# A change to a kernel

A Trainium2 kernel in raw Bass. Each change is traced through the code before it is run; then its result is given, and at the end why.

## The inputs

From the reference program:

~~~python
D_MODEL = 2048
BATCH = 1
SEQ = 256
DEPTH = 1
HEAD_DIM = 64
ATTN_WIDTH = D_MODEL // 2
N_Q_HEADS = ATTN_WIDTH // HEAD_DIM
N_KV_HEADS = N_Q_HEADS // 4
GQA_GROUP = N_Q_HEADS // N_KV_HEADS
N_BRANCH = 3
CMP_LEN = 32
CMP_STRIDE = 16
CMP_OVERLAP = CMP_LEN // CMP_STRIDE
SLC_LEN = 64
SLC_TOPK = 16
WINDOW = 512
Q_BLOCK = 64
CONV_CHANNELS = D_MODEL - ATTN_WIDTH
CONV_TAPS = 31
D_MIX = ATTN_WIDTH + CONV_CHANNELS
D_FF = ((8 * D_MODEL // 3 + 255) // 256) * 256
FFN_CONV_TAPS = 3
N_BUCKETS = 32
MAX_DISTANCE = 128
NORM_EPS = 1e-6
NEG_INF = -1e30
Q_COLS = ATTN_WIDTH
KV_COLS = N_BRANCH * 2 * N_KV_HEADS * HEAD_DIM
GATE_COLS = N_BRANCH * N_Q_HEADS
CONV_IN_COLS = 2 * CONV_CHANNELS
IN_COLS = Q_COLS + KV_COLS + GATE_COLS + CONV_IN_COLS
CHUNK = 64
Q_BLOCK_2 = 128
EPS = 1e-6
NEG_INF_2 = -1e30
MLA_HEADS = 16
MLA_Q_RANK = 768
MLA_KV_RANK = 512
MLA_NOPE = 128
MLA_ROPE = 64
MLA_V = 128
MLA_QK = MLA_NOPE + MLA_ROPE
ROPE_THETA = 10000.0
DIFF_HEADS = 8
def setup_inputs(seed=0):
    out = dict(first_inputs(seed))
    for name, value in second_inputs(seed + 1).items():
        if name != "x":
            out[name + "_2"] = value
    return out
def setup_inputs(seed=0):
    import zlib
    import numpy as np
    out = dict(_drawn_inputs(seed))
    spreads = {}
    factors = {'mix_norm_g': 3.949,
     'conv_b': 4.287,
     'conv_ln_g': 4.081,
     'conv_ln_b': 8.0,
     'ffn_norm_g': 3.248,
     'ffn_conv_b': 6.289,
     'attn_norm_g_2': 3.416,
     'b_gate_2': 21.687,
     'q_norm_g_2': 8.0,
     'kv_norm_g_2': 8.0,
     'lambda_k2_2': 4.734,
     'diff_norm_g_2': 24.047,
     'ffn_norm_g_2': 11.922,
     'final_norm_g_2': 21.855}
    for name, (base, spread) in spreads.items():
        noise = np.random.default_rng([zlib.crc32(name.encode()), seed]).standard_normal(out[name].shape)
        drawn = base * np.exp(spread * noise) if base else spread * noise
        out[name] = __import__('jax').numpy.asarray(drawn.astype(out[name].dtype))
    for name, factor in factors.items():
        out[name] = (out[name] * factor).astype(out[name].dtype)
    return out
~~~

## The kernel

This version passes the check below. Parts that the changes do not touch are left out, as marked.

~~~python
import math
from contextlib import ExitStack
import numpy as np
import concourse.bass as bass
from concourse import mybir
T = 256
D = 2048
P = 128
KT = D // P
QB = T // P
HD = 64
NQ, NKV = 16, 4
# ... lines 13 to 56 left out
CST = {}
# ... lines 58 to 65 left out
PHASES = [("conv", 32, 1, 16), ("kv", 24, 1, 12), ("gates", 2, 1, 1), ("q", 16, 1, 8), ("w_out_conv", 16, 1, 16),
# ... lines 67 to 105 left out
    before = sum(transfers(ph, k) for k in range(j + 1) if slot_of(ph, k)[0] == s)
# ... lines 107 to 155 left out
def program(nc, A, cst_d, out):
# ... lines 157 to 161 left out
    with ctx:
# ... lines 163 to 185 left out
        banks = ctx.enter_context(nc.psum_tensor("banks", [P, 8, 512], f32))
        bias_d = nc.dram_tensor("bias_by_distance", (NQ, 3 * P), f32, kind="Internal").ap()
        def c_(name, rows=P, a=0, b=None):
            lo, hi = CST[name]
            return cst[0:rows, lo + a:hi if b is None else lo + b]
# ... lines 191 to 225 left out
        S = [spare(800 * a, 800) for a in range(3)]
# ... lines 227 to 308 left out
        unit_used = sem("unit_used")
        chunk_out = sem("chunk_out")
# ... lines 311 to 330 left out
        def _(sp):
# ... lines 332 to 363 left out
            for t in range(CT):
                for u in range(4):
# ... lines 366 to 373 left out
                    if t >= CT - 3:
                        n = (4 * t + u) % 8 // 2 if t < CT - 1 else u
                        half, kv = n // 2, n % 2
                        lo, hi_ = half * HD, (half + 1) * HD
                        if t == CT - 1:
                            sp.dma_start(w2[lo:hi_, kv, :], A["cmp_w2"][0, kv]).then_inc(loaded["cmp"], 16)
                        elif u % 2 == 0:
                            sp.dma_start((w1k, w1v)[kv][lo:hi_], A["cmp_w1"][0, kv].rearrange("(l d) j -> d l j", d=HD)).then_inc(loaded["cmp"], 16)
# ... lines 382 to 395 left out
            for n in range(KT):
                halves("w_out_conv", 0, n, w_o, CT, CT, n * P, P)
# ... lines 398 to 474 left out
        def _(act):
# ... lines 476 to 591 left out
            def exps(h):
                act.wait_ge(sem("nsa_max"), h + 1)
                e, m, l = S_of(h), m_nsa[h % 3], l_nsa[h % 3]
                for j, (lo, hi_) in enumerate(NSA_SEG):
                    ins = nc.scalar.activation(e[:, lo:hi_], e[:, lo:hi_], ACT.Exp, bias=m[:, j:j + 1], scale=-1.0,
# ... lines 597 to 608 left out
            def next_hi(n):
                if n < 12:
                    hi("w_out_conv", 0, n + 4)
# ... lines 612 to 627 left out
            hi("w_out_conv", 0, 0)
            turned(0)
            hi("w_out_conv", 0, 1)
            exps(2)
            turned(1)
            hi("w_out_conv", 0, 2)
            exps(3)
            hi("w_out_conv", 0, 3)
# ... lines 636 to 756 left out
            def soft2(name, scale, i):
                for a in range(2):
                    act.wait_ge(sem(name + "_max"), 2 * i + (a + 1))
                    for b in range(QB):
                        lo, hi_ = (0, P) if b == 0 else (P, 3 * P)
                        ins = nc.scalar.activation(S2[:, a, lo:hi_], S2[:, a, lo:hi_], ACT.Exp,
# ... lines 763 to 890 left out
        def _(dve):
# ... lines 892 to 894 left out
            def lo(ph, i, j):
                s, r = slot_of(ph, j)
                n = unit_words(ph, j)
                dve.wait_ge(hi_ready, i * UPS[ph] + (U0[ph] + j + 1))
                v.tensor_tensor(w_lo[:, s, 0:n], w_raw[:, s, 0:n], w_hi[:, s, 0:n].bitcast(f32), ALU.subtract)\
                    .then_inc(lo_ready[s], 1)
            def lows(ph, i, j0, j1):
                for j in range(j0, j1):
                    lo(ph, i, j)
# ... lines 904 to 1097 left out
                if g == 1:
                    dve.wait_ge(sem("pos_turned"), 1)
                    link(v.tensor_copy(posT, banks[:, 5, 0:2 * CLEN].rearrange("p (a n) -> p a n", a=2)))
                    blocks(0)
                if g == 4:
                    hv, he = hid[:, 0, :, 0:2 * NCMP], hid[:, 1, :, 0:2 * NCMP]
                    dve.wait_ge(sem("hidden_mm"), 2)
                    v.tensor_copy(hv, banks[:, 6, 0:64].rearrange("p (a n) -> p a n", a=2)[:, :, 0:2 * NCMP]).then_inc(sem("hidden"), 1)
                if g == 5:
                    dve.wait_ge(sem("hidden_sigmoid"), 1)
                    v.tensor_tensor(hv, hv, he, ALU.mult).then_inc(sem("hidden_act"), 1)
                if g < 5:
                    taps(65 + 10 * g, 70 + 10 * g)
            taps(115, 120)
            used("gates", 0, 2)
            take(g_sb[0:NBR * NQ, :], 0, NBR * NQ)
            v_tokens(0)
            dve.wait_ge(sem("cmp_mm"), 1)
            v.tensor_copy(kcm[:, 0:2 * NCMP], banks[:, 5, 128:128 + 2 * NCMP])
            for a in range(2):
                ins = v.tensor_copy(vcm[0:NCMP, :, a * HD:(a + 1) * HD],
                                    banks[0:NCMP, 5 + a, 256:256 + 2 * HD].rearrange("p (a n) -> p a n", a=2))
            ins.then_inc(sem("cmp_kv"), 1)
            taps(120, 124)
            v.memset(small[:, 6:7], 0.0).then_inc(sem("conv_done"), 1)
            def scores(h):
                e, m = S_of(h), m_nsa[h % 3]
                late, early = banks[:, NSA_BANK[h % 3], :], banks[:, NSA_BANK[h % 3] + 1, :]
                bt = biasT[:, h // 2 // GRP * 2 * GRP + h % 2 * GRP + h // 2 % GRP, :]
                b1, c0 = bt[:, P:T], P + CLEN - 1
                dve.wait_ge(sem("nsa_scores"), h + 1)
                for j, src, b in ((4, late[:, 0:T], bt), (5, late[:, T:], bt), (1, early[:, 0:P], b1), (2, early[:, P:T], b1),
                                  (3, early[:, 256:256 + NCMP], bt[:, CLEN - 1::CSTR]),
                                  (0, early[:, 272:272 + NCMP0], bt[:, c0:c0 + CSTR * (NCMP0 - 1) + 1:CSTR])):
                    lo_, hi_ = NSA_SEG[j]
                    ins = v.tensor_tensor_reduce(e[:, lo_:hi_], src, b, -HD ** -0.5, 3e38, ALU.add, ALU.min, m[:, j:j + 1])
                ins.then_inc(sem("nsa_max"), 1)
            def weighted(h):
                e, l, c = S_of(h), l_nsa[h % 3], c_nsa[h % 3]
                head = h // 2 // GRP * 2 * GRP + h % 2 * GRP + h // 2 % GRP
                dve.wait_ge(sem("nsa_exp"), h + 1)
                link(v.reciprocal(l, l))
                three = lambda ap: ap.rearrange("p (b r) -> p b r", r=NBR)
                link(v.tensor_tensor(three(c), three(l), gtok[:, :, NBR * head:NBR * head + NBR], ALU.mult))
                for j, (lo_, hi_) in enumerate(NSA_SEG):
                    ins = v.tensor_scalar(e[:, lo_:hi_], e[:, lo_:hi_], c[:, j:j + 1], None, ALU.mult)
                ins.then_inc(sem("nsa_p"), 1)
            def take_q(g):
                used("q", 0, 4 * g + 4)
                for c in range(2):
                    take(qT[:, 2 * g + c, :], (g + 1) % 2 * 2 + c)
            dve.wait_ge(sem("conv_sum"), 1)
            link(v.tensor_scalar(nv_conv[:, 0, :], banks[:, 7, 0:T], 1.0 / CCH, None, ALU.mult))
            v.tensor_tensor(conv_y, conv_y, bcast(nv_conv[:, 0, :], CT), ALU.subtract).then_inc(sem("conv_centred"), 1)
            at.wait_for(sem("conv_centred"), 1)
            take_q(0)
            v_tokens(1)
            dve.wait_ge(sem("gates_turned"), 1)
            v.tensor_copy(gtok, banks[:, 6, 64:64 + QB * NBR * NQ].rearrange("p (b n) -> p b n", b=QB)).then_inc(sem("gates_tok"), 1)
            dve.wait_ge(sem("gates_sigmoid"), 1)
            g0 = gtok[:, 0, :].rearrange("p (h r) -> p h r", r=NBR)[:, :, 0]
            link(v.tensor_scalar(g0, g0, c_("sees"), None, ALU.mult))
            dve.wait_ge(sem("conv_sum"), 2)
            v.tensor_scalar(nv_conv[:, 0, :], banks[:, 7, T:], 1.0 / CCH, EPS, ALU.mult, ALU.add).then_inc(sem("variance"), 1)
            refine(ROOT["conv"], nv_conv)
            for t in range(CT):
                v.scalar_tensor_tensor(conv_y[:, t, :], conv_y[:, t, :], vcol("conv_ln_g", t), nv_conv[:, 2, :], ALU.mult, ALU.mult)\
                    .then_inc(sem("conv_scaled"), 1)
            lo("q", 0, 8)
            for t in range(CT):
                dve.wait_ge(sem("conv_sigmoid"), t + 1)
                v.scalar_tensor_tensor(conv_y[:, t, :], conv_y[:, t, :], vcol("conv_ln_b", t), conv_sq[:, t, :], ALU.add, ALU.mult)\
                    .then_inc(sem("conv_gated"), 1)
            lo("q", 0, 9)
            take_q(1)
            lo("q", 0, 10)
            for half in range(2):
                t = 4 * half
                dve.wait_ge(sem("conv_hi"), half + 1)
                v.tensor_tensor(yp[:, CT + t:CT + t + 4, T:], conv_y[:, t:t + 4, :], yp[:, CT + t:CT + t + 4, 0:T].bitcast(f32), ALU.subtract)\
# ... lines 1178 to 1185 stand in the diff
            weighted(1)
            lows("q", 0, 14, 16)
            lows("w_out_conv", 0, 0, 1)
            scores(2)
            scores(3)
            lows("w_out_conv", 0, 1, 2)
            weighted(2)
            take_q(3)
            lows("w_out_conv", 0, 2, 3)
            weighted(3)
            lows("w_out_conv", 0, 3, 4)
            def y_lo(n):
                dve.wait_ge(sem("nsa_hi"), n + 1)
                v.tensor_tensor(yp[:, n, T:], banks[:, 1, 0:T], yp[:, n, 0:T].bitcast(f32), ALU.subtract)\
                    .then_inc(sem("nsa_lo"), 1)
            def conv_out(n):
                used("w_out_conv", 0, n + 1)
                v.tensor_tensor(x[:, n, :], banks[:, 0 if n else 6, n % 2 * T:(n % 2 + 1) * T], x[:, n, :], ALU.add).then_inc(chunk_out, 1)
            def next_lo(n):
                if n < 12:
                    lo("w_out_conv", 0, n + 4)
                else:
                    lo("w_out", 0, n - 12)
            for n in range(NQ // 2):
                conv_out(2 * n)
                if n:
                    y_lo(n - 1)
                if 0 < n < NQ // 2 - 1:
                    scores(2 * n + 2)
                    scores(2 * n + 3)
                next_lo(2 * n)
                conv_out(2 * n + 1)
                if 0 < n < NQ // 2 - 1:
                    weighted(2 * n + 2)
                next_lo(2 * n + 1)
                if 0 < n < NQ // 2 - 1:
                    weighted(2 * n + 3)
            y_lo(NQ // 2 - 1)
            def residual(c0, b0=0):
                def run(i):
                    for c in range(c0, c0 + 2):
                        xt = tile(x, i * 4 + c)
                        link(v.tensor_tensor(xt, banks[:, b0 + c, 0:T], xt, ALU.add))
                        v.tensor_tensor(xt, banks[:, b0 + c, T:], xt, ALU.add).then_inc(chunk_out, 1)
                return run
            closing("w_out")
            spread_1()
            v.memset(ua[:, :, 0:FTAPS - 1], 0.0)
            link(v.memset(ug[:, :, 0:FTAPS - 1], 0.0))
            for p, (t0, n) in enumerate(PARTS):
                up, down, done = f"up1_{p}", f"down1_{p}", t0 // 2
                def conv_in(i, b0, buf):
                    for c in range(2):
                        take(buf[:, c, FTAPS - 1:], b0 + c)
                    scaled(buf[:, :, FTAPS - 1:], i * 4 + (C0[up] + b0 + 2 + LEAD)).then_inc(sem("conv_in"), 1)
                def conv(i, n, buf, dst, ch0):
                    at_ch = [i * 2 + (ch0 + t0 + c) for c in range(2)]
                    dve.wait_ge(sem("conv_first"), i * 2 + (2 * done + n + 1))
                    for k in range(FTAPS - 2, -1, -1):
                        for c in range(2):
                            ins = v.scalar_tensor_tensor(dst[:, c, :], buf[:, c, k:k + T],
                                                         vdyn("ffn_conv_w", at_ch[c] + k * 2 * FT), dst[:, c, :],
                                                         ALU.mult, ALU.add)
                        if k:
                            link(ins)
                    return ins
                def conv_step(i, last):
                    ph, nxt = (down, 0) if last else (up, i + 1)
                    used(up, i, 4)
                    conv_in(i, 0, ua)
                    lows(up, i, 7, 8)
                    link(conv(i, 0, ua, ca, 0))
                    lows(ph, nxt, 0, 3)
                    used(up, i, 8)
                    conv_in(i, 2, ug)
                    lows(ph, nxt, 3, 4)
                    conv(i, 1, ug, cg, FT).then_inc(sem("ffn_gate"), 1)
                    if not last:
                        lows(up, nxt, 4, 5)
                    dve.wait_ge(sem("ffn_sigmoid"), i + (done + 1))
# ... lines 1266 to 1291 left out
            for m in range(4, 32):
                lo(*(("down1_2", m // 12, m % 12) if m < 24 else lat_units[m - 24]))
# ... lines 1294 to 1329 left out
            for p in range(5):
# ... lines 1331 to 1335 left out
                if p:
                    lo(*lat_units[4 * p + 7])
                lat_low(p)
                if p < 4:
                    for m in range(4 * p + 8 if p else 10, 4 * p + 11):
                        lo(*lat_units[m])
# ... lines 1342 to 1358 left out
            for m in range(24, 26):
                lo(*lat_units[m])
# ... lines 1361 to 1377 left out
            lo(*lat_units[26])
# ... lines 1379 to 1524 left out
            for m in range(4, 41):
                lo(*(("w_out_2", m // 16, m % 16) if m < 32 else ("up2_0", 0, m - 32)))
# ... lines 1527 to 1538 left out
            for p, (t0, n) in enumerate(PARTS):
                up, down, done, nu = f"up2_{p}", f"down2_{p}", t0 // 4, n // 2
                def up_step(i, last):
# ... lines 1542 to 1544 left out
                    for b in range(QB):
# ... lines 1546 to 1548 left out
                        lo(up, i, 12 + b)
# ... lines 1550 to 1577 left out
                else:
# ... lines 1579 to 1585 left out
                    for m in range(9, 2 * n + 3):
                        if m < 2 * n:
                            lo(down, m // n, m % n)
# ... lines 1589 to 1615 left out
        def _(pe):
# ... lines 1617 to 1668 left out
            def free(ph, i, chunks):
                pe.wait_ge(chunk_out, i * CPS[ph] + (C0[ph] + chunks + LEAD))
            def gemm(ph, rhs, ktiles, operand, hooks=(), b_first=None, done=0):
                nu = UPS[ph] // 2
                ku = ktiles // nu
                def step(i, here={}, first=None):
                    for g in range(2):
                        free(ph, i, -2 + 2 * g)
# ... lines 1677 to 1744 left out
            for t in range(CT):
                free("conv", 0, 2 * t - 2)
# ... lines 1747 to 1782 left out
            for g in range(6):
                free("kv", 0, 2 * g - 2)
# ... lines 1785 to 1796 left out
            free("gates", 0, -2)
            for u in range(2):
                unit("gates", 0, u, 8 * u, 8, P, (0,), hp, KT - 1)
            pe.wait_ge(sem("hidden_act"), 1)
            for a in range(2):
                h = slice(a * HD, (a + 1) * HD)
                mm(banks[h, 5, 128:128 + 2 * NCMP], w2[h, 0, :], hid[h, 0, 0, 0:2 * NCMP], start=True, stop=True)
                for pr in range(2):
                    c = 256 + pr * HD
                    ins = mm(banks[0:NCMP, 5 + a, c:c + HD], hid[h, 0, 1, pr * NCMP:(pr + 1) * NCMP], w2[h, 1, :],
                             start=True, stop=True)
            ins.then_inc(sem("cmp_mm"), 1)
            free("kv", 0, 8)
            v_turn(1)
            def scores(n):
                pr = n // GRP
                if n:
                    pe.wait_ge(sem("nsa_pt"), 2 * n - 1)
                heads = [(slice(a * HD, (a + 1) * HD), NSA_BANK[(2 * n + a) % 3]) for a in range(2)]
                for br in range(2):
                    for r, b in heads:
                        mm(banks[:, b, br * T:(br + 1) * T], qT[r, n, P:T], kvT[r, 1 + br, 0, pr, :], start=True, stop=True)
                    for r, b in heads:
                        mm(banks[:, b + 1, br * P:(br + 1) * P], qT[r, n, 0:P], kvT[r, 1 + br, 0, pr, 0:P], start=True, stop=True)
                kc = kcm[:, pr * NCMP:(pr + 1) * NCMP]
                for r, b in heads:
                    mm(banks[:, b + 1, 256:256 + NCMP], qT[r, n, P:T], kc[r], start=True, stop=True)
                for r, b in heads:
                    mm(banks[:, b + 1, 272:272 + NCMP0], qT[r, n, 0:P], kc[r, 0:NCMP0], start=True, stop=True).then_inc(sem("nsa_scores"), 1)
            def turns(h):
                e, s = S_of(h), NSA_BANK[h % 3]
                pe.wait_ge(sem("nsa_p"), h + 1)
                for c, lo_ in enumerate((512, 0, 640, 256)):
                    turn(banks[:, s, c * P:(c + 1) * P], e[:, lo_:lo_ + P])
                for c, lo_ in enumerate((128, 384)):
                    turn(banks[:, s + 1, c * P:(c + 1) * P], e[:, lo_:lo_ + P])
                turn(banks[0:NCMP0, s + 1, 256:384], e[:, 784:784 + NCMP0])
                turn(banks[0:NCMP, s + 1, 384:512], e[:, 768:768 + NCMP]).then_inc(sem("nsa_turned"), 1)
            for g in range(4):
                free("q", 0, 2 * g - 2 if g else -1)
                for u in range(4):
                    unit("q", 0, 4 * g + u, 4 * u, 4, GC, ((g + 1) % 2 * 2, (g + 1) % 2 * 2 + 1), hp, KT - 1)
                    if (g, u) == (0, 2):
                        pe.wait_ge(sem("conv_done"), 1)
                        sums(banks[:, 7, 0:T], conv_y, CT).then_inc(sem("conv_sum"), 1)
                    if (g, u) == (1, 0):
                        pe.wait_ge(sem("conv_squares"), 1)
                        sums(banks[:, 7, T:], conv_sq, CT).then_inc(sem("conv_sum"), 1)
                    if (g, u) == (3, 0):
                        turns(0)
                    if (g, u) == (3, 1):
                        free("q", 0, 6)
                        scores(1)
                    if (g, u) == (3, 2):
                        turns(1)
                if g == 0:
                    free("gates", 0, 1)
                    pe.wait_ge(sem("v_tok"), 1)
                    pe.wait_ge(sem("cmp_kv"), 1)
                    v_turn(2)
                    for b in range(QB):
                        ins = turn(banks[:, 6, 64 + b * NBR * NQ:64 + (b + 1) * NBR * NQ], g_sb[0:NBR * NQ, b * P:(b + 1) * P], NBR * NQ)
                    ins.then_inc(sem("gates_turned"), 1)
                if g == 1:
                    pe.wait_ge(sem("v_tok"), 2)
                    pe.wait_ge(sem("cmp_kv"), 1)
                    pe.wait_ge(sem("gates_tok"), 1)
                    pe.wait_ge(sem("variance"), ROOT["conv"])
                    scores(0)
            def values(n):
                pr = n // GRP
                pe.wait_ge(sem("nsa_pt"), 2 * n + 2)
                if n:
                    pe.wait_ge(sem("nsa_lo"), n)
                for j in range(6):
                    for a in range(2):
                        r = slice(a * HD, (a + 1) * HD)
                        o, (pa, pb) = banks[r, 1, 0:T], pt_of(2 * n + a)
                        dst, vt, pt = ((o, vtm[:, 0, 0, pr, r], pa[:, 0:T]), (o, vtm[:, 1, 0, pr, r], pa[:, T:2 * T]),
                                       (o[:, P:T], vtm[:, 0, 1, pr, r], pb[:, 0:P]), (o[:, P:T], vtm[:, 1, 1, pr, r], pb[:, P:T]),
                                       (o[:, 0:P], vcm[0:NCMP0, pr, r], pb[0:NCMP0, 256:384]),
                                       (o[:, P:T], vcm[0:NCMP, pr, r], pb[0:NCMP, 384:512]))[j]
                        ins = mm(dst, vt, pt, start=j == 0, stop=j == 5, skip_group_check=True)
# ... lines 1880 to 1886 stand in the diff
            conv_unit(0)
            turns(2)
            free("q", 0, 8)
            conv_unit(1)
            values(0)
            conv_unit(2, 0, CT // 2)
            for n in range(1, NQ // 2):
                if n > 1:
                    turns(2 * n)
                conv_unit(2 * n, CT // 2, CT)
                if n < NQ // 2 - 1:
                    scores(n + 1)
                turns(2 * n + 1)
                conv_unit(2 * n + 1)
                values(n)
                if n < NQ // 2 - 1:
                    conv_unit(2 * n + 2, 0, CT // 2)
            gemm("w_out", yp, CT, lambda u: (sem("nsa_lo"), 4 * u + 4), [{}], 6)
            def x_by_token(q):
                free("up1_0", 0, 0)
                if q:
                    pe.wait_ge(sem("x_by_token"), QB * q)
                for b in range(QB):
                    for j in range(4):
                        ins = turn(banks[:, (4, 7)[b], j * P:(j + 1) * P], x[:, 4 * q + j, b * P:(b + 1) * P])
                ins.then_inc(sem("x_token_turned"), 1)
            def h_turn(k, c):
                if k == 3:
                    pe.wait_ge(sem("x_gained"), 2 * c + 2)
                else:
                    pe.wait_ge(chunk_out, C0["w_out_2"] + 2 * c + 2 + LEAD)
                if c:
                    pe.wait_ge(sem("gained_lo"), KT * NTH[k] + 4 * c)
                for t in range(4 * c, 4 * c + 4):
                    for b in range(QB):
                        ins = turn(banks[:, 4 + t % 4 // 2, t % 2 * T + b * P:t % 2 * T + (b + 1) * P], x[:, t, b * P:(b + 1) * P])
                ins.then_inc(sem("h_turned"), 1)
            for p, (t0, n) in enumerate(PARTS):
                down, nu = f"down1_{p}", n // 2
                gemm(f"up1_{p}", hp, KT, normed(1), [{(0, 2): stats, (1, 0): lambda: spread(0)},
                                                     {(0, 3): lambda: x_by_token(0), (1, 2): lambda: x_by_token(1)},
                                                     {(0, 3): lambda: x_by_token(2), (1, 2): lambda: x_by_token(3)}] if p == 0 else [])
                if p < 2:
                    with pe.Fori(0, STEPS[down]) as i:
                        for g in range(2):
                            free(down, i, -2 + 2 * g)
                            for u in range(nu):
                                wide(down, i, nu * g + u, 2 * u, 2, yp, n - 1, 2 * g, (sem("mid"), t0 // 2 + u + 1))
                else:
                    pe.wait_ge(sem("x_by_token"), QB * 4)
                    for c in range(4):
                        free(down, c // 2, -2 + c % 2 * 2)
                        for u in range(nu):
                            if u == 3 and c:
                                h_turn(3, c - 1)
                            wide(down, c // 2, nu * (c % 2) + u, 2 * u, 2, yp, n - 1, c % 2 * 2, (sem("mid"), t0 // 2 + u + 1))
            for j, (g, u) in enumerate(LATE):
                if u == 0:
                    free("latent", 0, -2 + 2 * g)
                if j == 3:
                    h_turn(3, 3)
                if j == 7:
                    spread(1)
                unit("latent", 0, j, 4 * u, 4, GC, (2 * g, 2 * g + 1), hp, KT - 1, normed(3)(u))
            gemm("latent", hp, KT, normed(3), (), None, 1)
            free("latent_last", 0, -2)
            for u in range(4):
                unit("latent_last", 0, u, 4 * u, 4, GC, (0, 1), hp, KT - 1)
            mm(banks[:, 6, T:T + 2], ones, small[:, 8:10], start=True, stop=True).then_inc(sem("lambda_mm"), 1)
            free("latent_last", 0, 0)
            for u in range(2):
                unit("kpe", 0, u, 8 * u, 8, P, (3,), hp, KT - 1)
            def latent_sums():
                for at, t, count in ((0, 0, QT // 2), (2, QT, QT // 2 + 2)):
                    pe.wait_ge(sem("latent_summed"), count)
                    for b in range(QB):
                        ins = mm(banks[:, 4, at + b:at + b + 1], latsq[:, t, b * P:(b + 1) * P], ones[:, 0:1],
                                 start=at + b == 0, stop=True, skip_group_check=True)
                ins.then_inc(sem("latent_sum"), 1)
            lat_kv = latp[:, QT:QT + KVT, :]
# ... lines 1967 to 1976 left out
            def mla(i, last):
                ph = "mla"
                free(ph, i, 0)
                unit(ph, i, 2, 0, 4, GC, (3, 7), lat_kv, KVT - 1, (sem("latent_lo"), (QT + KVT) // 2))
                free(ph, i, 2)
                by_tokens(ph, i, 3, 0, 4, lat_kv, KVT - 1)
                free(ph, i, 5)
# ... lines 1984 to 2007 left out
            free("mla", 0, -1)
# ... lines 2009 to 2015 left out
            def diff_q(i):
                free("diff", i, -2)
                for u in range(4):
                    unit("diff", i, u, 4 * u, 4, GC, (0, 1), hp, KT - 1)
            def diff(i, last):
# ... lines 2021 to 2024 left out
                free(ph, i, 0)
                piece(1, 0, 4, (2, 3))
                free(ph, i, 2)
# ... lines 2028 to 2059 left out
            for c in range(4):
                free("w_out_2", c // 2, -2 + c % 2 * 2)
# ... lines 2062 to 2073 left out
            for p, (t0, n) in enumerate(PARTS):
                up, down, nu = f"up2_{p}", f"down2_{p}", n // 2
                def up_step(i, between=None):
                    for g in range(2):
                        free(up, i, -2 + 2 * g)
# ... lines 2079 to 2085 left out
                for c in range(4 if p < 2 else 3):
                    i, g = divmod(c, 2)
                    free(down, i, -2 + 2 * g)
# ... lines 2089 to 2092 left out
                if p == 2:
                    free(down, 1, 0)
# ... lines 2095 to 2122 left out
~~~

## The check

Each version is built for the chip and then run in the instruction-level simulator with its race detector on. The run must end, and the outputs must be finite and agree with the reference within bounds. A version can fail by a data race, a semaphore race, a deadlock, NaN or inf, wrong values, a read of memory that it has not written, or a refusal by the build. The simulator fills memory that was never written with NaN and refuses most reads of bytes that still belong to an earlier tile.

## Change 1, to the kernel above

~~~diff
--- before.py
+++ after.py
@@ -1178,8 +1178,8 @@
                     .then_inc(sem("mixed"), 1)
             lo("q", 0, 11)
             scores(0)
+            lo("q", 0, 12)
             scores(1)
-            lo("q", 0, 12)
             weighted(0)
             lo("q", 0, 13)
             take_q(2)
@@ -1880,7 +1880,7 @@
                 ins.then_inc(sem("nsa_pv"), 1)
             def conv_unit(n, k1=0, k2=CT):
                 if k1 == 0 and n:
-                    free("w_out_conv", 0, n)
+                    free("w_out_conv", 0, n - 1)
                 folded("w_out_conv", n, CT, k1, k2, banks[:, 0 if n else 6, n % 2 * T:(n % 2 + 1) * T], yp, KT - 1)
             pe.wait_ge(sem("mixed"), 2)
             pe.wait_ge(sem("nsa_pt"), 2)
~~~

### Trace

1. The hunks, in order.
 - Hunk 1, vector queue: `lo("q", 0, 12)` moves from after `scores(1)` to before it. It touches `w_lo`/`w_raw`/`w_hi` slots, `hi_ready`, `lo_ready`, and the order against `nsa_scores`/`nsa_max`.
 - Hunk 2, tensor queue: in `conv_unit(n)`, `free("w_out_conv", 0, n)` becomes `free("w_out_conv", 0, n - 1)`. The wait on `chunk_out` drops by one for n = 1..15. It touches bank 0 (halves 0:T and T:2T) and bank 6.

2. Hunk 1: can the moved `lo` deadlock? On the tensor queue in group g = 3: unit 12, `turns(0)`, unit 13, `free("q", 0, 6)`, `scores(1)`, unit 14, `turns(1)`, unit 15. The hook position relative to the unit is printed: `unit(...)` comes first, then the `if (g, u) == ...` bodies. Tensor `scores(1)` therefore follows unit 13.
 - Vector `scores(1)` waits `nsa_scores >= 2`. Tensor `scores(0)` raises it once per head a = 0, 1, giving 2 after g = 1. So vector `scores(0)` and `scores(1)` both depend only on tensor `scores(0)`.
 - `lo("q", 0, 12)` waits `hi_ready` for unit 12, produced on the scalar queue. Does the scalar engine wait for `nsa_max` 2 (`exps(1)`) before producing hi 12? The scalar lines between `exps(0)` and `exps(2)` are left out. If `exps(1)` preceded hi 12, there would be a cycle; nothing printed shows that.
 - Slot reuse by unit 12 was already required in the earlier order, and no vector instruction between the two positions except `scores(1)` feeds it. The hang is therefore open only through the unseen scalar order.

3. Hunk 2: what does `free` count? `pe.wait_ge(chunk_out, i * CPS[ph] + (C0[ph] + chunks + LEAD))`. For `w_out_conv`, `conv_out(n)` increments `chunk_out` once each. Calibration of `chunks`: `conv` uses `free("conv", 0, 2 * t - 2)` before t, and the gemm uses `-2 + 2 * g`. The latter lets group 0 begin with the prior phase's final two chunks outstanding.
 - `h_turn` waits `C0["w_out_2"] + 2 * c + 2 + LEAD` for chunks 0..2c+1 of that phase to be in x. So `C0 + m + LEAD` means m chunks of the phase are drained.
 - The old `free(…, n)` before `conv_unit(n)` thus meant chunks 0..n-1 had been drained; the new one means only chunks 0..n-2.

4. Banks by hand. `conv_unit(n)` writes `banks[:, 0 if n else 6, n % 2 * T:(n % 2 + 1) * T]`.
 - n = 0: bank 6, columns 0:256.
 - n = 1: bank 0, columns 256:512. n = 2: bank 0, columns 0:256. n = 3: bank 0, columns 256:512.
 Vector `conv_out(n)` reads the same address.
 Under the new wait, `conv_unit(2)` starts when chunk 0 is drained, while `conv_out(1)` may be reading bank 0 columns 256:512. The columns are disjoint, so no value is overwritten: columns 0:256 were last read by `conv_out(0)` only in bank 6. For n = 3, `conv_out(1)` is drained, which covers its own columns 256:512, but `conv_out(2)` may be reading columns 0:256.

5. Do disjoint columns save it? The Trainium skill's PSUM page says collisions go by bank × 32-partition quadrant, not address: a TensorE write with a VectorE read of the same bank raises `PSUM_COLLISION`, disjoint columns included. All 128 partitions are touched by both sides. So only ordering can keep tensor `conv_unit(n)` and vector `conv_out(n-1)` apart.

6. Is there another wait that orders them? Tensor sequence: `conv_unit(0)`, `turns(2)`, `free("q", 0, 8)`, `conv_unit(1)`, `values(0)`, `conv_unit(2, 0, CT // 2)`.
 - `values(0)` waits `nsa_pt >= 2`, already met by the printed `pe.wait_ge(sem("nsa_pt"), 2)`.
 - `conv_unit(2, 0, CT // 2)` waits for chunk 0 only. Its weight wait concerns `lo_ready` of unit 2, and `lows("w_out_conv", 0, 2, 3)` runs on the vector queue before `conv_out(0)`. That gives no ordering after `conv_out(1)`.
 - `conv_out(1)` waits `used("w_out_conv", 0, 2)`, which is unit 1's completion. As soon as it completes, vector may read bank 0 while tensor writes it.
 Between lie `values(0)` matmuls on bank 1, which only add time, not an edge.

7. A middle trip: n = 3. Tensor: `turns(6)`, `conv_unit(6, CT // 2, CT)`, `scores(4)`, `turns(7)`, `conv_unit(7)`. `turns(7)` waits `nsa_p >= 8`, from `weighted(7)`. Vector trip n = 3 runs `conv_out(6)`, `y_lo(2)`, and later `conv_out(7)`; `weighted(7)` occurs in trip 2, before `conv_out(6)`. So `conv_unit(7)` is not held behind `conv_out(6)`. Last: `conv_unit(15)` needs `conv_out(13)` only, and trip 7 has no later edge printed.

8. `has_written` is a second concern: bank 0 groups start with chunk flags through `folded`, whose body is left out. Groups here are sequential on the tensor queue, so the data already summed stays; bits clearing harms nothing finished.

9. Forecast: the dropped edge leaves vector `conv_out(n-1)` reading bank 0 unordered with tensor `conv_unit(n)` writing it, from n = 2 on. The race detector should report this PSUM bank conflict. A hang from hunk 1 is only possible, resting on unseen scalar lines, and ranks second; it would come earlier if present.

Verdict before the run: it fails with a data race (chance of passing: 8 in 100).

### Result

The version failed with a data race.

~~~text
PsumBankConflict: PSUM bank conflict (core 0): PE WRITE(banks) and the earlier DVE READ(banks) both use PSUM bank 0, partitions 0-31, and nothing orders them: the earlier instruction is DVE instruction #488 and engine PE is only synchronized with DVE instructions through #486.
Prior Instruction I-7220 : DVE TensorTensor wait:S[unit_used]>=80 out=[dt.float32@x_set+256:[[4096, 128], [1, 256]]] in=[dt.float32@banks_set+256:[[4096, 128], [1, 256]], dt.float32@x_set+256:[[4096, 128], [1, 256]]] op=AluOpType.add  update:S[chunk_out]++1
Current Instruction I-12132 :  PE Matmult wait:S[lo_ready0]>=21 out=[dt.float32@banks_set:[[4096, 128], [1, 256]]] in=[dt.float32r@yp_set+4096:[[8192, 128], [1, 256]], dt.float32r@w_two_set:[[9216, 128], [1, 128]]] start_tensor_calc=True stop_tensor_calc=False tile_size=(128, 128) tile_position=(0, 0) 
~~~

## Why change 1 failed

Another version passed the same check. Against the failing version:

~~~diff
--- before.py
+++ after.py
@@ -1880,7 +1880,7 @@
                 ins.then_inc(sem("nsa_pv"), 1)
             def conv_unit(n, k1=0, k2=CT):
                 if k1 == 0 and n:
-                    free("w_out_conv", 0, n - 1)
+                    free("w_out_conv", 0, n if n > 1 else 0)
                 folded("w_out_conv", n, CT, k1, k2, banks[:, 0 if n else 6, n % 2 * T:(n % 2 + 1) * T], yp, KT - 1)
             pe.wait_ge(sem("mixed"), 2)
             pe.wait_ge(sem("nsa_pt"), 2)
~~~

Vector `conv_out(n)` reads the bank that tensor `conv_unit(n)` filled: bank 6 for n = 0, bank 0 for every later n. With `free("w_out_conv", 0, n - 1)`, `conv_unit(2)` waits on `chunk_out` only for chunk 0. The vector order is `conv_out(0)`, `next_lo(0)`, `conv_out(1)`, which fits the message's "#486" as the last synchronised instruction and #488 as the racing one. I-7220 uses `x_set+256` and `banks_set+256`, so it is `conv_out(1)`. I-12132 writes `banks_set` at offset 0 with `start_tensor_calc=True`: an even unit, by the order likely `conv_unit(2)`. The columns differ but the bank is the same. The deciding rule is on the Trainium skill's PSUM page, and the message applies it: engines collide by bank and 32-partition quadrant, not by address.

The repair's `n if n > 1 else 0` makes `conv_unit(2)` wait for two chunks, and restores the wait on `conv_out(n - 1)` for every n from 2. That is a cure. For n = 1 the loose wait stays and is harmless here: `conv_out(0)` reads bank 6 while `conv_unit(1)` writes bank 0. The first kernel was protected by `free("w_out_conv", 0, n)`.

A chip would be harmed where the two overlap: the PSUM page gives `PSUM_COLLISION` and wrong read data (not run).

The trace in hindsight. The forecast was right. Steps 5 and 6 decided it: same bank despite separate columns, and no other wait between `conv_unit(2)` and `conv_out(1)`. One aside in step 4 is muddled rather than false: "columns 0:256 were last read by conv_out(0) only in bank 6"; `conv_out(0)` reads bank 6, so it is no read of bank 0 at all. The conclusion does not depend on it. Step 2's possible hang rested on left-out scalar lines. The passing version keeps the moved `lo("q", 0, 12)`, so that doubt closes in the simulator. Step 8 rested on the unseen body of `folded`; the message's `start_tensor_calc=True stop_tensor_calc=False` fits its reading. Step 7's later pairs were not reported by the run.

To carry over. When a wait before a matmul group is loosened by one chunk, find for each n which bank the still-undrained chunk is being read from: separate column halves of one PSUM bank still need an order, separate banks do not.
